# A change to a kernel

A Trainium2 kernel in raw Bass. Each change is traced through the code before it is run; then its result is given, and at the end why.

## The inputs

From the reference program:

~~~python
D_MODEL = 1024
BATCH = 1
SEQ = 256
DEPTH = 2
GROUP_WIDTH = D_MODEL // 2
D_MIX = 3 * GROUP_WIDTH
ATTN_HEADS = 4
ATTN_HEAD_DIM = GROUP_WIDTH // (2 * ATTN_HEADS)
Q_BLOCK = 128
SSD_HEAD_DIM = 64
SSD_HEADS = GROUP_WIDTH // SSD_HEAD_DIM
SSD_GROUPS = 2
SSD_STATE = 128
SSD_CONV = 4
SSD_CHUNK = 128
SSD_XBC = GROUP_WIDTH + 2 * SSD_GROUPS * SSD_STATE
SC_WIDTH = GROUP_WIDTH
SC_CONV = 3
D_FF = 2816
N_EXPERTS = 8
TOP_K = 2
D_FF_EXPERT = 3584
MOE_BLOCK = 256
EPS = 1e-6
QK_WIDTH = ATTN_HEADS * 2 * ATTN_HEAD_DIM
IN_WIDTHS = (QK_WIDTH, QK_WIDTH, ATTN_HEADS * 2 * ATTN_HEAD_DIM,
             GROUP_WIDTH, SSD_XBC, SSD_HEADS,
             SC_WIDTH, SC_WIDTH, SC_WIDTH)
IN_COLS = sum(IN_WIDTHS)
IN_SPLITS = tuple(int(v) for v in np.cumsum(IN_WIDTHS)[:-1])
kernel_name = 'hymba_style_diffattn_ssd_shortconv_moe'
~~~

The reference program's inputs, by name, type and shape:

~~~text
x: float32 [1, 256, 1024]
c: float32 [1, 1024]
w_mod: float32 [2, 1024, 6144]
b_mod: float32 [2, 6144]
norm_mix_pre: float32 [2, 1024]
norm_mix_post: float32 [2, 1024]
norm_ffn_pre: float32 [2, 1024]
norm_ffn_post: float32 [2, 1024]
w_in: float32 [2, 1024, 4616]
w_out: float32 [2, 1536, 1024]
lambda_qk: float32 [2, 4, 64]
attn_subln: float32 [2, 128]
ssd_conv_w: float32 [2, 4, 1024]
ssd_conv_b: float32 [2, 1024]
ssd_dt_bias: float32 [2, 8]
ssd_a_log: float32 [2, 8]
ssd_d: float32 [2, 8]
ssd_norm: float32 [2, 512]
sconv_w: float32 [2, 3, 512]
ffn_w1: float32 [1, 1024, 2816]
ffn_w3: float32 [1, 1024, 2816]
ffn_w2: float32 [1, 2816, 1024]
moe_router: float32 [1, 1024, 8]
moe_w1: float32 [1, 8, 1024, 3584]
moe_w3: float32 [1, 8, 1024, 3584]
moe_w2: float32 [1, 8, 3584, 1024]
~~~

## The kernel

This version passes the check below. Parts that the changes do not touch are left out, as marked.

~~~python
import math
from contextlib import ExitStack
import concourse.bass as bass
from concourse import mybir
ALU = mybir.AluOpType
ACT = mybir.ActivationFunctionType
AX = mybir.AxisListType
F32 = mybir.dt.float32
F32R = mybir.dt.float32r
I32 = mybir.dt.int32
U32 = mybir.dt.uint32
P = 128
# ... lines 13 to 16 left out
DEPTH = 2
# ... lines 18 to 26 left out
KT = D // P
# ... lines 28 to 55 left out
PARTS = 4
NMOD = 6 * PARTS
FIRST_MOD = 2 * PARTS
# ... lines 59 to 72 left out
    7: [("pt", 0), ("sc", 1), ("decay", 0)],
    8: [("pv", 0), ("pt", 1), ("sc", 2)],
    9: [("pv", 1), ("pt", 2), ("sc", 3), ("ssd", 0)],
    10: [("pv", 2), ("pt", 3), ("sc", 4), ("decay", 1)],
    11: [("pv", 3), ("pt", 4), ("sc", 5)],
    12: [("pv", 4), ("pt", 5), ("sc", 6), ("ssd", 1)],
    13: [("pv", 5), ("pt", 6), ("sc", 7)],
    14: [("pv", 6), ("pt", 7)],
    15: [("pv", 7)],
    17: [("attT", 0)],
}
BEHIND = {
    0: [("dt_sp", 0), ("conv", 0)], 1: [("conv_out", 0), ("conv", 1)], 2: [("conv_out", 1), ("cum_sub", 0), ("conv", 2)],
    3: [("conv_out", 2), ("conv", 3)], 4: [("conv_out", 3), ("tile", 0)],
    5: [("tok_out", 0)],
    6: [("exp", 0), ("pd", 0), ("tile", 1)],
    7: [("pt_out", 0), ("exp", 1), ("dec_exp", 0), ("pd", 1), ("dec_cb", 0), ("tile", 2)],
    8: [("pt_out", 1), ("pv_out", 0), ("exp", 2), ("pd", 2), ("tile", 3)],
    9: [("pt_out", 2), ("pv_out", 1), ("exp", 3), ("pd", 3), ("y", 0), ("tile", 4)],
    10: [("pt_out", 3), ("pv_out", 2), ("exp", 4), ("dec_exp", 1), ("pd", 4), ("dec_cb", 1), ("tile", 5)],
    11: [("pt_out", 4), ("pv_out", 3), ("exp", 5), ("pd", 5), ("tile", 6)],
    12: [("pt_out", 5), ("pv_out", 4), ("exp", 6), ("pd", 6), ("y", 1), ("tile", 7)],
    13: [("pt_out", 6), ("pv_out", 5), ("exp", 7), ("pd", 7), ("sconv", 0)],
    14: [("pt_out", 7), ("pv_out", 6), ("sconv_split", 0)],
    15: [("pv_out", 7), ("att_ss", 0), ("sconv", 1)],
    16: [("attnorm", 0), ("sconv_split", 1)],
    17: [("zy", 0), ("attmix", 0), ("ssdnorm", 0)],
}
WITHIN = {0: [("ssdn", 0), ("tile", 8)], 1: [("tile", 9)], 2: [("ssdT", 0), ("tile", 10)], 3: [("tile", 11)]}
# ... lines 102 to 113 stand in the diff
        small += [("S", "w1", c, 0), ("S", "w1", c, 1), ("S", "w3", c, 0), ("S", "w3", c, 1)]
        if c:
            small += [("S", "w2", c - 1, 0), ("S", "w2", c - 1, 1)]
    small += [("S", "w2", NSMALL * NCH - 1, 0), ("S", "w2", NSMALL * NCH - 1, 1)]
    slots = []
    for ch in range(NCH):
        behind = [4, 4 if ch == 0 else 5, 6, 6, 5, 4] if ch < NCH - 1 else [7, 7, 7, 7, 3, 0]
        for (kind, half), n in zip([("w1", 0), ("w1", 1), ("w3", 0), ("w3", 1), ("w2", 0), ("w2", 1)], behind):
            slots.append(("B", kind, ch, half))
            slots += small[:n]
            del small[:n]
    assert not small and len(slots) == G_SLOTS
    return slots
GROUP = group()
AT = {slot: g for g, slot in enumerate(GROUP)}
LAST_C = NSMALL * NCH - 1
def steps_at(*steps):
    table = {}
    for g, step in steps:
        table.setdefault(min(g, G_SLOTS - 1), []).append(step)
    return table
def s_at(c):
    return max(AT["S", "w3", c, 1], AT["S", "w2", c - 1, 1] if c else 0)
def b_at(ch):
    return AT["B", "w3", ch, 1] + 3
def sum_at(j):
    return AT["S", "w2", NCH * j + NCH - 1, 1]
def lag(c):
# ... lines 142 to 167 left out
def dve_rows(l, i):
    return [k for k in range(KT // PARTS) if k not in pe_rows(l, i)]
def starts(l, i):
    return not any(dve_rows(l, m) for m in range(i - i % PARTS, i))
def schedule():
    s = []
    staged = [DEPTH * (NOUT + len(WOUT_ORDER)) + 3 * NQ]
    def split(l=0):
        if staged[0]:
            staged[0] -= 1
            s.append(("split", l, 0))
    def sums(l, v):
        s.extend([("modcol", l, 2 * v), ("modcol", l, 2 * v + 1)])
    def mods(l, a, b):
        for i in range(a, b):
            if pe_rows(l, i):
                s.append(("pemod", l, i))
            if dve_rows(l, i):
                s.append(("mod", l, i))
    mods(0, 0, PARTS)
    s.append(("xn", 0, 0))
    s.append(("params", 0, 0))
    sums(0, 0)
    mods(0, PARTS, FIRST_MOD - 1)
    s.append(("pebias", 0, 0))
    mods(0, FIRST_MOD - 1, FIRST_MOD)
    s.append(("xnT", 0, 0))
    sums(0, 1)
    split()
    s.append(("modfin", 0, 0))
    for l in range(DEPTH):
        if l:
# ... lines 200 to 205 stand in the diff
                s.append(("mod",) + tiles[j] if name == "tile" else (name, l, j))
        for i in range(NOUT):
            if i == 0:
                for _ in range(1 if l else LEAD - 1):
                    split()
            s.append(("out", l, i))
            steps(BESIDE.get(i, []))
            split(l)
            if l == 0 and i == 0:
                s.append(("lam", 0, 0))
            s.extend(("modcol", l, 2 * v + half) for v, half in SUM_AT[l].get(i, []))
            steps(BEHIND.get(i, []))
            if i == max(SUM_AT[l]):
                s.append(("modfin", l, 1))
            if l and i == 14:
                steps([("tile", 8)])
# ... lines 222 to 241 stand in the diff
            whole = [tiles[m][0:1] + (tiles[m][1] // PARTS,) for m in range(PARTS - 1, len(tiles), PARTS)]
            made = summed = 0
            for q in range(NQ + 1):
                for step in (("up", q), ("gate", q), ("down", q - 1)):
                    if step[1] not in range(NQ):
                        continue
                    if step == ("down", NQ - 1):
                        s.append(("grow", l, 1))
                        s.append(("modfin", 1, 0))
                    s.append((step[0], l, step[1]))
# ... lines 252 to 258 stand in the diff
                        if summed == 2:
                            s.append(("modfin", 0, 3))
# ... lines 261 to 267 stand in the diff
WIDE = ["pre_mix", "post_mix", "pre_ffn", "post_ffn"]
RMS_OF = dict(pre_mix=D, ssd=GW // SG, attn=2 * HD, post_mix=D, pre_ffn=D, post_ffn=D)
def lam_init(layer):
    return 0.8 - 0.6 * math.exp(-0.3 * layer)
def build(nc, x, c, w_mod, b_mod, norm_mix_pre, norm_mix_post, norm_ffn_pre, norm_ffn_post,
          w_in, w_out, lambda_qk, attn_subln, ssd_conv_w, ssd_conv_b, ssd_dt_bias,
          ssd_a_log, ssd_d, ssd_norm, sconv_w, ffn_w1, ffn_w3, ffn_w2,
          moe_router, moe_w1, moe_w3, moe_w2, out):
    def k_rows(w, k0, nk, col, n):
        return w.rearrange("(t p) n -> p t n", p=P)[:, k0:k0 + nk, col:col + n]
    def out_slot(l, i):
        kind, half = OUTS[i]
        if kind in TOKEN_MAJOR:
            return k_rows(w_in[l], half * 4, 4, OFF[kind], 512)
        return k_rows(w_in[l], 0, KT, OFF[kind] + 256 * half, 256)
    def mod_tile(l, i):
        return k_rows(w_mod[l], KT // PARTS * (i % PARTS), KT // PARTS, D * (i // PARTS), D)
    SCHED = schedule()
    of_step = {"out": out_slot,
               "wout": lambda l, n: k_rows(w_out[l], 2 * WOUT_ORDER[n], 2, 0, D),
               "up": lambda l, q: k_rows(ffn_w1[0], 0, KT, q * 256, 256),
               "gate": lambda l, q: k_rows(ffn_w3[0], 0, KT, q * 256, 256),
               "down": lambda l, q: k_rows(ffn_w2[0], 2 * q, 2, 0, D)}
    staged_src = [of_step[name](l, i) for name, l, i in SCHED if name in of_step]
    ND = len(staged_src)
    staged_at = {step: k for k, step in enumerate(one for one in SCHED if one[0] in of_step)}
    stream = []
    stream_of, stream_of_mod, stream_of_pe = [], [], []
    for name, l, i in SCHED:
        if name in ("mod", "pemod"):
            if name == "pemod" or not pe_rows(l, i):
                stream.append([mod_tile(l, i), None, None])
            (stream_of_pe if name == "pemod" else stream_of_mod).append(len(stream) - 1)
            stream[-1][1 if name == "mod" else 2] = len(stream_of_pe if name == "pemod" else stream_of_mod)
        elif name == "split":
            stream.append([staged_src[len(stream_of)], None, None])
            stream_of.append(len(stream) - 1)
    NS = len(stream)
    used_by = {n: k + 1 for k, n in enumerate(stream_of)}
    assert len(stream_of) == ND and all(n in used_by for n in range(NS - RING, NS))
# ... lines 308 to 313 left out
    assert len(JOB) == JOB_SLOTS and JOB_SLOTS % MRING == 0 and G_SLOTS % MRING == 0 and JOB_SLOTS % JSTAGES == 0
# ... lines 315 to 324 left out
    with ExitStack() as ctx:
# ... lines 326 to 353 left out
        gcol = sb("gcol", [P, DEPTH, 2, KT])
# ... lines 355 to 357 left out
        ident = sb("ident", [P, P])
# ... lines 359 to 463 left out
        epick = m("epick", [P, NCOL, NE])
        larger = epick[:, 0:NE, :]
        ejobf = m("ejobf", [P, NCOL - 1])
        fold = m("fold", [P, SMALL])
        sx = m("sx", [P, KT, 2 * SMALL], F32R)
        def big(a):
            return a.rearrange("p (k n) -> p k n", k=4)[:, :, 0:BIG]
        m_big, a_big_hi, a_big_lo = big(m_act[:].rearrange("p t n -> p (t n)")), *[
            big(a[:].rearrange("p t k n -> p (t k n)")) for a in (a_hi, a_lo)]
        s_up, s_gate = gate_row[0:SMALL, :].rearrange("p (two n) -> p two n", two=2), gate_rows[0:SMALL, :, :]
        s_silu, s_act = m_silu[:, 0:FCH // 2], m_silu[:, FCH // 2:]
        s_sum, s_raw = y_back[:, 1, 0, :], y_back[:, 1, 1, :]
        b_sum = xn
        gsel = y_back[:, 1].rearrange("p t d -> p (t d)")[:, 0:(2 + NSMALL) * TT * P].rearrange(
            "p (j t n) -> p j t n", j=2 + NSMALL, t=TT)
        G_BIG2, G_BIG1, G_SMALL = 0, 1, 2
        njf = m("njf", [P, 1])
        FIRST_ROWS = (G_SMALL, G_BIG2, G_BIG1)
        LATER_ROWS = tuple(range(G_SMALL + 1, G_SMALL + NSMALL))
        ROWS_OF = FIRST_ROWS + LATER_ROWS
        def rows_n(j):
            return P if j < G_SMALL else SMALL
        def x_rows(j):
            n = ROWS_OF.index(j) % 3
            return (xg[:] if n == 0 else h_tok[:, n - 1, :])[0:rows_n(j)]
        h_rows = nc.dram_tensor("tokens", (SEQ, D), F32, kind="Internal").ap()
        y_rows = nc.dram_tensor("moe_rows", ((NCOL + 1) * P, D), F32, kind="Internal").ap()
        ps = ctx.enter_context(nc.psum_tensor("ps", [P, 8, 512], F32))
# ... lines 492 to 500 stand in the diff
        def whole_vector(n):
            l, v = n // 6, n % 6
            return 1 + max(k for k, (ll, i) in enumerate(mod_tiles) if (ll, i // PARTS) == (l, v))
        FIN_AT = {fin: n + 1 for n, fin in enumerate((l, i) for name, l, i in SCHED if name == "modfin")}
        PEB = 1
        SSDB = 3
        DTC, ACC, ALC, CBC = 0, 16, 32, 256
# ... lines 508 to 514 stand in the diff
        SUP, SGATE = 6, 7
        def ahead(job):
            return 0 if isinstance(job, int) else job * JOB_SLOTS + G_SLOTS
        def ahead_landed(job):
            return 0 if isinstance(job, int) else job * (16 * JOB_SLOTS // MRING) + 16 * G_SLOTS // MRING
        def moe_raw(i):
            p = i % MRING
            return ring[:, (NS + p) % RING, :] if p < RING else extra_raw[:]
        def moe_lo(i):
            p = i % MRING
            return ring_lo[:, (NS + p) % RING, :] if p < RING else extra_lo[:]
        def moe_landed(i):
            p = i % MRING
            n = (NS + p) % RING
            return (landed[n], 16 * (len(range(n, NS, RING)) + i // MRING + 1)) if p < RING else (
                extra_landed, 16 * (i // MRING + 1))
        PART = SLOT // 2
        def big_of(bank, f):
            return ps[:, bank + f, :].rearrange("p (k n) -> p k n", k=2)[:, :, 0:BIG]
        def small_cols(bank):
            return ps[:, bank, 0:FCH // 2]
        def parts_of(i, job=0):
            here = 0 if isinstance(job, int) else job * (2 * JOB_SLOTS) + 2 * G_SLOTS
            return [here + (ND + 2 * i + part + 1) for part in range(2)]
        def columns(part):
            return slice(part * PART, (part + 1) * PART)
        GD = ND + JOB_SLOTS
        landed = [sem(f"weights_landed{i}") for i in range(RING)]
        extra_landed = sem("extra_landed")
# ... lines 544 to 547 left out
        macc_ready = sem("macc_ready")
        mcol_done = sem("mcol_done")
# ... lines 550 to 562 left out
        mod_ready = sem("mod_ready")
        grow_done = sem("grow_done")
        grow_ready = sem("grow_ready")
# ... lines 566 to 720 left out
        def _(pool):
# ... lines 722 to 725 left out
            nc.gpsimd.memset(ident[:], 0.0)
            nc.gpsimd.drain()
            nc.gpsimd.affine_select(out=ident[:], in_=ident[:], compare_op=ALU.not_equal, fill=1.0,
# ... lines 729 to 760 left out
            assert len(cleared) == CLEARED
# ... lines 762 to 847 left out
        def _(act):
# ... lines 849 to 872 left out
            nc.scalar.copy(ident_r[:], ident[:])
# ... lines 874 to 900 left out
            for name, l, i in SCHED:
# ... lines 902 to 922 left out
                elif name == "norm":
                    n = 2 * l + i
                    act.wait_ge(mod_ready, FIN_AT[(l, 0) if i == 0 else LAST_FIN[l]])
# ... lines 926 to 959 left out
                elif name == "dec_exp":
                    act.wait_ge(row_done, 2 * l + i + 1)
                    for h in range(SH):
                        last = nc.scalar.activation(decay[:, h, :], pair(4)[:, h * P:(h + 1) * P], ACT.Exp,
# ... lines 964 to 1005 left out
                elif name == "ssdT":
                    act.wait_ge(ssdT, l + 1)
                    for j in range(4):
                        last = nc.scalar.activation(h_hi[:, 4 + j, :], pair(4)[:, j * SEQ:(j + 1) * SEQ], ACT.Identity,
# ... lines 1010 to 1012 left out
                elif name == "grow":
# ... lines 1014 to 1016 left out
                    nc.scalar.copy((gate_row if i == 0 else gate_last if l else gate_ffn)[:],
                                   pair(grow_bank(l, i))).then_inc(grow_ready, 1)
                elif name == "post":
                    if (l, i) == (0, 1):
                        act.wait_ge(rows_cleared, 16 * CLEARED)
                    for t in range(TT):
# ... lines 1023 to 1026 left out
                        square_block(l, ("post_mix", "post_ffn")[i], t, pair(4 * i + 2 * t))
# ... lines 1028 to 1068 left out
            def expert(job, first):
# ... lines 1070 to 1083 left out
                if not first:
                    act.wait_ge(st_used, ahead(job) + (ND + 1))
                    act.wait_ge(y_free, job + 1)
                    nc.scalar.copy(y_e[:], pair(YB)).then_inc(ye_out, 1)
# ... lines 1088 to 1111 left out
            for g in range(G_SLOTS):
# ... lines 1113 to 1117 left out
                for step, c in GROUP_ACT.get(g, ()):
                    if step == "y0":
                        act.wait_ge(st_used, GD)
                        act.wait_ge(y_free, 1)
                        nc.scalar.copy(y_e[:], pair(YB)).then_inc(ye_out, 1)
# ... lines 1123 to 1148 left out
                    elif step == "raw":
# ... lines 1150 to 1152 left out
                        nc.scalar.copy(s_raw, pair(YB)).then_inc(sraw_ready, 1)
                    elif step == "sum":
# ... lines 1155 to 1157 left out
                        nc.scalar.copy(s_sum[0:SMALL, :], pair(YB)[0:SMALL, :]).then_inc(ssum_out, 1)
# ... lines 1159 to 1183 left out
        def _(dve):
            nc.vector.memset(praw[:], 0.0).then_inc(zeroed, 1)
            def per_head(a):
                return a.unsqueeze(2).to_broadcast([P, SH, SP_])
# ... lines 1188 to 1223 left out
            def post_norm(l, s):
                name = ("post_mix", "post_ffn")[s]
                dve.wait_ge(grow_ready, 2 * l + s + 1)
                for t in range(TT):
                    dve.wait_ge(xs_ready, block_of(l, name, t))
                    gated(t, pair(4 * s + 2 * t), gate_ffn if s else gate_row)
# ... lines 1230 to 1232 left out
            for name, l, i in SCHED:
# ... lines 1234 to 1241 left out
                elif name == "mod":
                    n = stream_of_mod[n_macc]
                    vector = 6 * l + i // PARTS
                    dve.wait_ge(landed[n % RING], 16 * (n // RING + 1))
                    if i % PARTS == 0 and vector >= 2:
                        dve.wait_ge(mcol_done, 2 * (vector - 1))
                    w = ring[:, n % RING, :].rearrange("p (k n) -> p k n", k=KT // PARTS)
                    acc = macc[vector % 2][:]
                    for k in dve_rows(l, i):
                        kt = KT // PARTS * (i % PARTS) + k
# ... lines 1252 to 1259 left out
                elif name == "modfin":
                    first, end = FINS[l, i]
# ... lines 1262 to 1264 left out
                    nc.vector.tensor_tensor(modc[:, l, a:b], ps[:, mod_bank(l, first), a:b], bias, ALU.add)
                    nc.vector.drain()
                    for s, (pre, post) in enumerate((("pre_mix", "post_mix"), ("pre_ffn", "post_ffn"))):
# ... lines 1268 to 1271 left out
                        if a <= o + 2 * KT < b:
                            nc.vector.tensor_tensor(gcol[:, l, s], modc[:, l, o + 2 * KT:o + 3 * KT],
                                                    cols(1, GAIN[post] + KT * l, KT), ALU.mult)
                    nc.vector.drain().then_inc(mod_ready, 1)
# ... lines 1276 to 1317 left out
                elif name == "dt_sp":
                    dve.wait_ge(dt_mm, l + 1)
                    bias = small[:, DT_BIAS, SH * l:SH * (l + 1)].unsqueeze(1).to_broadcast([P, TT, SH])
# ... lines 1321 to 1346 left out
                    an = aexp[:, SH * l:SH * (l + 1)].unsqueeze(1).to_broadcast([P, TT, SH])
# ... lines 1348 to 1366 left out
                elif name == "dec_cb":
                    dve.wait_ge(dec_ready, 2 * l + i + 1)
                    for g in range(SG):
                        cb = ps[:, SSDB, CBC + g * P:CBC + (g + 1) * P].unsqueeze(1).to_broadcast([P, 4, P])
# ... lines 1371 to 1386 left out
                elif name == "ssdn":
                    r = rq(l, "ssd")
                    dve.wait_ge(rstd_ready, 2 * l + 2)
                    for t in range(TT):
                        rs = rstd[:, r, t * SG:(t + 1) * SG].unsqueeze(2).to_broadcast([P, SG, 256])
# ... lines 1392 to 1416 left out
                elif name == "sc":
# ... lines 1418 to 1424 left out
                    mk = maskq[:].rearrange("p a n -> p (a n)")[:, SEQ - n:SEQ].unsqueeze(1).to_broadcast([P, 2, n])
# ... lines 1426 to 1445 left out
                elif name == "attnorm":
                    r = rq(l, "attn")
                    dve.wait_ge(rstd_ready, 2 * l + 1)
                    for t in range(TT):
                        rs = rstd[:, r, t * HEADS:(t + 1) * HEADS].unsqueeze(2).to_broadcast([P, HEADS, P])
# ... lines 1451 to 1461 left out
                elif name == "ssdT":
                    for j in range(4):
                        if j % 2 == 0:
                            dve.wait_ge(mixh_ready, 6 * l + 5 + j // 2)
                        last = nc.vector.scalar_tensor_tensor(out=h_lo[:, 4 + j, :], in0=pair(4)[:, j * SEQ:(j + 1) * SEQ],
# ... lines 1467 to 1536 left out
            nc.vector.tensor_tensor(fold[:], ident[:, 0:SMALL], ident[:, SMALL:], ALU.add)
# ... lines 1538 to 1543 left out
            def ranks():
# ... lines 1545 to 1549 left out
                nc.vector.tensor_tensor(larger[:], key[:].unsqueeze(1).to_broadcast([P, NE, NE]),
                                        key[:].unsqueeze(2).to_broadcast([P, NE, NE]), ALU.is_gt)
# ... lines 1552 to 1567 left out
            def more_jobs():
# ... lines 1569 to 1583 left out
                nc.vector.tensor_tensor(epick[:], ohk[:], iota[:, 0:NE].unsqueeze(1).to_broadcast([P, NCOL, NE]), ALU.mult)
                nc.vector.tensor_tensor(pick[:, 0, new], ohk[:, new], cap[:].unsqueeze(1).to_broadcast([P, EXTRA, NE]), ALU.mult)
# ... lines 1586 to 1592 left out
            def by_column(table, by_expert):
                nc.vector.memset(table[:, :, NCOL:], 0.0)
                for t in range(TT):
                    nc.vector.tensor_tensor(pick[:, t], by_expert[:, t, :].unsqueeze(1).to_broadcast([P, NCOL, NE]),
# ... lines 1597 to 1600 left out
            def places_by_column():
                by_column(mskj, msk)
                by_column(posj, pose)
                nc.vector.tensor_tensor(posj[:, :, 0:NCOL], posj[:, :, 0:NCOL],
                                        shift[:].unsqueeze(1).to_broadcast([P, TT, NCOL]), ALU.subtract)
# ... lines 1606 to 1622 left out
            def back_rows():
# ... lines 1624 to 1636 left out
                nc.vector.tensor_tensor(row_of[:], pose[:], cap[:].unsqueeze(1).to_broadcast([P, TT, NE]), ALU.is_ge)
# ... lines 1638 to 1642 left out
                nc.vector.tensor_tensor(row_of[:], row_of[:], far[:].unsqueeze(1).to_broadcast([P, TT, NE]), ALU.mult)
# ... lines 1644 to 1646 left out
                nc.vector.tensor_tensor(row_of[:], row_of[:], base[:].unsqueeze(1).to_broadcast([P, TT, NE]), ALU.add)
# ... lines 1648 to 1710 left out
            for g in range(G_SLOTS):
# ... lines 1712 to 1715 left out
                for step, c in GROUP_DVE.get(g, ()):
# ... lines 1717 to 1739 left out
                    elif step == "bsum":
                        for n_half, t in enumerate(half_order(c)):
# ... lines 1742 to 1745 left out
                            part, total = pair(2 - 2 * t)[0:HALF_BIG, :], b_sum[0:HALF_BIG, t, :]
# ... lines 1747 to 1772 left out
            def to_tokens(t):
                dve.wait_ge(back_done, t + 1)
                nc.vector.tensor_tensor(y_moe[:, t, :], pair(2 * t), y_moe[:, t, :], ALU.add)
                nc.vector.drain().then_inc(ysub_done, 1)
            to_tokens(0)
            dve.wait_ge(grow_ready, 2 * DEPTH)
# ... lines 1779 to 1784 left out
        def _(pe):
# ... lines 1786 to 1793 left out
            mm = nc.tensor.matmul
            def product(dst, left, right, start, stop):
                (lh, ll), (rh, rl) = left, right
                mm(dst, lh, rh, start=start, stop=False)
                mm(dst, lh, rl, start=False, stop=False)
                return mm(dst, ll, rh, start=False, stop=stop)
            def first_product(n, dst, wh, wl):
                for k in range(KT):
                    if k % 2 == 0:
                        pe.wait_ge(hh_ready, 4 * n + k // 2 + 1)
                    mm(dst, wh[:, k, 0:P], h_hi[:, k, :], start=(k == 0), stop=False)
                    mm(dst, wl[:, k, 0:P], h_hi[:, k, :], start=False, stop=False)
                for k in range(KT):
                    if k % 2 == 0:
                        pe.wait_ge(hl_ready, 4 * n + k // 2 + 1)
                    mm(dst, wh[:, k, 0:P], h_lo[:, k, :], start=False, stop=(k == KT - 1))
# ... lines 1810 to 1813 left out
                if tile < 4:
                    return att_hi[:, tile, s], att_lo[:, tile, s]
                if tile >= 8:
                    return sc_hi[:, tile - 8, s], sc_lo[:, tile - 8, s]
                return h_hi[:, tile, s], h_lo[:, tile, s]
            def blocks_last(by_block):
                pairs = [(t, k) for k in range(2) for t in range(TT)]
                return sorted(pairs) if by_block else pairs
            def keep_busy(bank, n):
                for _ in range(n):
                    mm(ps[:, bank, :], ident_r[:], mask_r[:].unsqueeze(1).to_broadcast([P, 4, P]), start=True, stop=True)
            n_pemod = 0
            for name, l, i in SCHED:
                if name == "pemod":
                    n = stream_of_pe[n_pemod]
                    n_pemod += 1
                    pe.wait_ge(c_ready, 1)
                    pe.wait_ge(landed[n % RING], 16 * (n // RING + 1))
                    w = ring[:, n % RING, :].rearrange("p (k n) -> p k n", k=KT // PARTS)
                    o = KT * (i // PARTS)
                    for j in range(KT):
                        for k in pe_rows(l, i):
                            kt = KT // PARTS * (i % PARTS) + k
                            last = mm(ps[:, PEB, o + j:o + j + 1], w[:, k, j * P:(j + 1) * P],
                                      c_act[:, kt:kt + 1], start=(k == pe_rows(l, i)[0]), stop=(k == pe_rows(l, i)[-1]))
                    last.then_inc(pe_mod_done, 1)
                elif name == "modcol":
                    v = i // 2
                    if (l, i) == (0, 2 * FINS[0, 1][0]):
# ... lines 1843 to 1849 stand in the diff
                        last = mm(ps[:, mod_bank(l, v), KT * v + j:KT * v + j + 1],
                                  macc[(6 * l + v) % 2][:, j * P:(j + 1) * P], ones[:, 0:1], start=True, stop=True)
                    last.then_inc(mcol_done, 1)
                elif name == "params":
                    pe.wait_ge(par_landed, 14 * 16)
                    for j in range(3):
                        last = nc.tensor.transpose(ps[:, SSDB, j * P:(j + 1) * P], praw[:, j, :], ident[:])
                    last.then_inc(parT, 1)
# ... lines 1858 to 1871 stand in the diff
                            for j in range(2):
                                kt = 2 * g + j
                                last = nc.tensor.transpose(
                                    ps[:, norm_bank(l, i, g), j * SEQ + t * P:j * SEQ + (t + 1) * P],
                                    xn[:, t, kt * P:(kt + 1) * P], ident[:])
                            if t == TT - 1:
                                last.then_inc(xnT_ready, 1)
                    if n == 0:
                        pe.wait_ge(keep_ready, 1)
                        keep_busy(0, 7)
                elif name == "norm":
                    n = 2 * l + i
                    if n < 3:
                        keep_busy(0 if n == 2 else 1, (5, 2, 2)[n])
                elif name == "out":
                    kind, half = OUTS[i]
                    n = NOUT * l + i
                    if kind in TOKEN_MAJOR:
                        if half == 0 and n:
                            pe.wait_ge(proj_out, n)
                        wh, wl = weights(l, name, i)
                        for t in range(TT):
                            for k in range(4):
                                kt = 4 * half + k
                                s = slice(t * P, (t + 1) * P)
                                last = product(ps[:, t, :], (h_hi[:, kt, s], h_lo[:, kt, s]), (wh[:, k, :], wl[:, k, :]),
                                               kt == 0, kt == KT - 1)
                        last.then_inc(st_used, 1)
                    else:
                        if n >= 2:
                            pe.wait_ge(proj_out, n - 1)
                        wh, wl = weights(l, name, i)
                        for j in range(2):
                            if i == 0 and j == 0:
                                first_product(2 * l, ps[:, 0, 0:SEQ], wh, wl)
                                continue
                            s = slice(j * P, (j + 1) * P)
                            for k in range(KT):
                                last = product(ps[:, i % 2, j * SEQ:(j + 1) * SEQ], (wh[:, k, s], wl[:, k, s]),
                                               (h_hi[:, k, :], h_lo[:, k, :]), k == 0, k == KT - 1)
# ... lines 1912 to 1917 stand in the diff
                                      start=(k == 0), stop=(k == KT - 1))
                    last.then_inc(dt_mm, 1)
                elif name == "cum":
                    pe.wait_ge(dt_ready, l + 1)
                    for t in range(TT):
                        mm(ps[:, SSDB, ACC + SH * t:ACC + SH * (t + 1)], upper[:], dA[:, t, :], start=True, stop=True)
                    mm(ps[:, SSDB, ALC:ALC + SH], ones[:], dA[:, 0, :], start=True, stop=True).then_inc(cum_done, 1)
                elif name == "tok":
                    pe.wait_ge(conv_done, 4 * l + 4)
                    for t in range(TT):
                        for j in range(4):
                            nc.tensor.transpose(ps[:, 4 + t, j * P:(j + 1) * P], convT[:, j, t * P:(t + 1) * P], ident[:])
                    pe.wait_ge(cum_sub, l + 1)
                    for g in range(SG):
                        last = nc.tensor.transpose(ps[:, SSDB, CBC + g * P:CBC + (g + 1) * P], convT[:, 4 + g, 0:P], ident[:])
                    last.then_inc(tok_done, 1)
                elif name == "decay":
                    if i == 0:
                        pe.wait_ge(tok_act, l + 1)
                        pe.wait_ge(xdt_ready, l + 1)
                    else:
                        pe.wait_ge(y_out, 2 * l + 1)
                        pe.wait_ge(state_ready, l + 1)
                    for b in range(2):
                        mm(ps[:, 4 + b, :], ident_r[:], mask_r[:].unsqueeze(1).to_broadcast([P, 4, P]), start=True, stop=False)
                        for h in range(4):
                            mm(ps[:, 4 + b, h * P:(h + 1) * P], dA[:, i, 4 * b + h:4 * b + h + 1].to_broadcast([P, P]),
                               upper[:], start=False, stop=(h == 3))
                    for g in range(SG):
                        last = mm(ps[:, SSDB, CBC + g * P:CBC + (g + 1) * P], convT[:, 4 + g, i * P:(i + 1) * P],
                                  convT[:, 6 + g, i * P:(i + 1) * P], start=True, stop=True)
                    last.then_inc(row_done, 1)
                elif name == "ssd":
                    pe.wait_ge(mt_ready, 2 * l + i + 1)
                    for h in range(SH):
                        mm(ps[:, 4, h * SP_:(h + 1) * SP_], decay[:, h, :], xdt[:, i, h * SP_:(h + 1) * SP_],
                           start=True, stop=True)
                    for g in range(SG):
                        w = slice(g * 256, (g + 1) * 256)
                        if i == 0:
                            last = mm(ps[:, 5, w], b_tok[:, g, :], xdte[:, w], start=True, stop=True)
                        else:
                            last = mm(ps[:, 5, w], convT[:, 6 + g, P:2 * P], prev[:, w], start=True, stop=True)
                    last.then_inc(y_done, 1)
                elif name == "ssdT":
                    pe.wait_ge(vn_ready, l + 1)
                    for j in range(4):
                        for t in range(TT):
                            last = nc.tensor.transpose(pair(4)[:, j * SEQ + t * P:j * SEQ + (t + 1) * P],
                                                       ytok[:, t, j * P:(j + 1) * P], ident[:])
                    last.then_inc(ssdT, 1)
                elif name == "sc":
# ... lines 1970 to 1975 left out
                    for m in range(2):
                        o = slice(m * HD, (m + 1) * HD)
                        if m:
                            nc.tensor.drain()
                        last = mm(ps[:, 6, m * SEQ:m * SEQ + n], qT[o, h, t * P:(t + 1) * P], kT[o, h, 0:n],
                                  start=True, stop=True)
                    last.then_inc(sc_done, 1)
                elif name == "pt":
                    pe.wait_ge(pd_ready, NU * l + i + 1)
                    for k in range(i % TT + 1):
                        last = nc.tensor.transpose(ps[:, 7, k * P:(k + 1) * P], pd[:, i % 2, k * P:(k + 1) * P], ident[:])
                    last.then_inc(pt_done, 1)
                elif name == "pv":
                    h, t = i // TT, i % TT
                    pe.wait_ge(pt_ready, NU * l + i + 1)
                    if i == 0:
                        pe.wait_ge(proj_out, NOUT * l + NOUT_V)
                    if NU * l + i >= 1:
                        pe.wait_ge(pv_out, NU * l + i)
                    for k in range(t + 1):
                        last = mm(ps[:, 7, 256:384], ptT[:, i % 2, k * P:(k + 1) * P], v_tok[:, k, h * P:(h + 1) * P],
                                  start=(k == 0), stop=(k == t))
                    last.then_inc(pv_done, 1)
                elif name == "attT":
                    pe.wait_ge(on_ready, l + 1)
                    for t in range(TT):
                        for h in range(HEADS):
                            last = nc.tensor.transpose(ps[:, 6 + t, h * P:(h + 1) * P], o_tok[:, t, h * P:(h + 1) * P], ident[:])
# ... lines 2004 to 2019 stand in the diff
                    if i == 0:
                        pe.wait_ge(mod_ready, FIN_AT[l, 1])
                        pe.wait_ge(mt_ready, 2 * l + 2)
                    pe.wait_ge(mixl_ready, 4 * l + MIX_STEP[i])
                    wh, wl = weights(l, name, i)
                    for t, k in sorted(blocks_last(True), reverse=True) if i == 0 else blocks_last(i == 5):
                        if i == 0 and (t, k) == (0, 1):
                            pe.wait_ge(proj_out, NOUT * (l + 1))
                        for half in range(2):
                            s = slice(half * 512, (half + 1) * 512)
                            last = product(ps[:, 2 * t + half, :], mix_parts(2 * r + k, t), (wh[:, k, s], wl[:, k, s]),
                                           i == 0 and k == 1, i == 5 and k == 1)
                        if i == 5 and (t, k) == (0, 1):
                            last.then_inc(y_first, 1)
                    last.then_inc(st_used, 1)
                elif name in ("up", "gate"):
                    b = 0 if name == "up" else 1
                    if i:
                        pe.wait_ge(f_ac if b else f_sl, i)
                    wh, wl = weights(l, name, i)
                    for j in range(2):
                        if i == 0 and b == 0 and j == 0:
                            first_product(2 * l + 1, ps[:, 0, 0:SEQ], wh, wl)
                            continue
                        s = slice(j * P, (j + 1) * P)
                        for k in range(KT):
                            last = product(ps[:, b, j * SEQ:(j + 1) * SEQ], (wh[:, k, s], wl[:, k, s]),
                                           (h_hi[:, k, :], h_lo[:, k, :]), k == 0, k == KT - 1)
# ... lines 2048 to 2060 left out
            for k in range(KT):
                if k % 2 == 0:
                    pe.wait_ge((hT_ready, hTa_ready)[k // 2 % 2], 2 * (2 * DEPTH - 1) + k // 4 + 1)
                for t in range(TT):
                    last = mm(ps[:, LGB + t, 0:NE], hT[:, k, t * P:(t + 1) * P], wrt[:, k, :],
                              start=(k == 0), stop=(k == KT - 1))
            last.then_inc(lg_done, 1)
            def to_tokens(g):
                for k in range(4):
                    last = nc.tensor.transpose(ps[:, 4 + g % 2, k * P:(k + 1) * P],
                                               hT[:, (g % 2) * 4 + k, (g // 2) * P:(g // 2 + 1) * P], ident[:])
# ... lines 2072 to 2077 left out
            mm(ps[:, RB, 24:40], ones[:], msk[:, 0, :].unsqueeze(1).to_broadcast([P, TT, NE]), start=True, stop=False,
               skip_group_check=True)
            mm(ps[:, RB, 16:32], strict[:], msk[:].rearrange("p t e -> p (t e)"), start=False, stop=False, skip_group_check=True)
            mm(ps[:, RB, 32:40], ones[:], msk[:, 1, :], start=False, stop=True, skip_group_check=True).then_inc(pos_done, 1)
            pe.wait_ge(htok_h, 2)
            to_tokens(3)
            def places(job):
                pe.wait_ge(sel_ready, job + 1)
                for t in range(TT):
                    last = mm(ps[:, IDXB, 0:1], sel[:, t, :], tok_id[:, t:t + 1], start=(t == 0), stop=(t == TT - 1))
                last.then_inc(pos_ready, 1)
            def group_places(group, n):
                pe.wait_ge(gsel_ready, n)
                for j in group:
                    for t in range(TT):
                        last = mm(ps[0:rows_n(j), IDXB, j:j + 1], gsel[:, j, t, 0:rows_n(j)], tok_id[:, t:t + 1],
                                  start=(t == 0), stop=(t == TT - 1), skip_group_check=True)
                last.then_inc(gidx_done, 1)
            def gather_small(j, bank):
                pe.wait_ge(g_landed[G_SMALL + j], 16)
                for kt in range(KT):
                    last = nc.tensor.transpose(ps[:, bank, kt * SMALL:(kt + 1) * SMALL],
                                               x_rows(G_SMALL + j)[:, kt * P:(kt + 1) * P], ident[0:SMALL, 0:SMALL])
                last.then_inc(gx_done, 1)
            def gather_big(j):
                pe.wait_ge(g_landed[j], 16)
                for g in range(2):
                    for k in range(4):
                        kt = 4 * g + k
                        last = nc.tensor.transpose(ps[:, XB[g], k * P:(k + 1) * P], x_rows(j)[:, kt * P:(kt + 1) * P], ident[:])
                    last.then_inc(gx_done, 1)
            def gather(job, banks=XB):
                pe.wait_ge(xg_landed, job * 16)
                for g in range(2):
                    for k in range(4):
                        kt = 4 * g + k
                        last = nc.tensor.transpose(ps[:, banks[g], k * P:(k + 1) * P], xg[:, kt * P:(kt + 1) * P], ident[:])
                    last.then_inc(xt_done, 1)
            pe.wait_ge(sel_ready, 1)
            for g in range(2):
                pe.wait_ge(htok_h, 3 + g)
                for k in range(4):
                    kt = 4 * g + k
                    for t in range(TT):
                        last = mm(ps[:, XB[g], k * P:(k + 1) * P], h_tok[:, t, kt * P:(kt + 1) * P], sel[:, t, :],
                                  start=(t == 0), stop=(t == TT - 1))
                last.then_inc(xt_done, 1)
            def both(bank, left, rh, rl, start, stop):
                if not stop:
                    mm(ps[:, bank, :], left, rh, start=start, stop=False)
                last = mm(ps[0:SMALL, bank, :], left[:, 0:SMALL], rl, start=False, stop=False)
                return mm(ps[:, bank, :], left, rh, start=False, stop=True) if stop else last
            def small_transposes(bank, rows):
                for k in range(4):
                    for part in range(2):
                        last = mm(ps[:, bank, k * SMALL:(k + 1) * SMALL], rows[:, part, k * P:(k + 1) * P],
                                  ident[0:SMALL, 0:SMALL], start=(part == 0), stop=(part == 1), is_transpose=True)
                return last
            def expert(job, first=False):
                slot = [0]
                def job_weights(kind):
                    i = slot[0]
                    assert JOB[i][0] == kind
# ... lines 2141 to 2144 left out
                def transpose(ch):
                    pe.wait_ge(m_ac, job * NCH + (ch + 1))
                    for k in range(4):
                        last = nc.tensor.transpose(ps[:, TPB, k * P:(k + 1) * P], m_act[:, ch % 2, k * P:(k + 1) * P], ident[:])
                    last.then_inc(m_tp, 1)
# ... lines 2150 to 2199 left out
            for g, (who, kind, c, h) in enumerate(GROUP):
# ... lines 2201 to 2206 left out
                if who == "B" and kind != "w2":
                    if c and h == 0:
                        pe.wait_ge(b_out, TT * c)
                    for k in range(4):
# ... lines 2211 to 2214 left out
                        for f in range(4):
                            dst = big_of(0 if kind == "w1" else 2, f // 2)[:, f % 2].rearrange("p (t n) -> p t n", t=TT)
                            cols = slice(f * P, (f + 1) * P)
                            mm(dst, wh[:, k, cols], x_hi, start=(kt == 0 and f % 2 == 0), stop=False, skip_group_check=True)
                            mm(dst, wh[:, k, cols], x_lo, start=False, stop=False, skip_group_check=True)
                            last = mm(dst, wl[:, k, cols], x_hi, start=False, stop=(kt == KT - 1), skip_group_check=True)
# ... lines 2221 to 2268 left out
                for step, c in GROUP_PE.get(g, ()):
# ... lines 2270 to 2278 left out
                    elif step == "sum":
                        pe.wait_ge(sraw_ready, c + 1)
                        for half in range(2):
                            last = mm(ps[0:SMALL, YB + half, :], fold[:], s_raw[:, half * 512:(half + 1) * 512],
# ... lines 2283 to 2291 left out
            for t in range(TT):
                last = nc.tensor.transpose(ps[:, IDXB, t * P:(t + 1) * P], sel[:, t, :], ident[:])
# ... lines 2294 to 2298 left out
            for t in range(TT):
                for half in range(2):
                    last = mm(ps[:, 2 * t + half, :], selT[:, t, :], y_e[:, half * 512:(half + 1) * 512],
# ... lines 2302 to 2308 left out
def kernel(**inputs):
# ... lines 2310 to 2315 left out
    for name in _INS:
        a = _np.ascontiguousarray(inputs[name])
        arrays[f"in_{name}_dram"] = a
        args.append(nc.dram_tensor(f"in_{name}_dram", a.shape, _mybir.dt.from_np(a.dtype), kind="ExternalInput").ap())
    for i, (shape, dtype) in enumerate(_OUTS):
        dt = _mybir.dt.from_np(_np.dtype(dtype))
        args.append(nc.dram_tensor(f"out_{i}_dram", shape, dt, kind="ExternalOutput").ap())
# ... lines 2323 to 2325 left out
~~~

## The check

Each version is built for the chip and then run in the instruction-level simulator with its race detector on. The run must end, and the outputs must be finite and agree with the reference within bounds. A version can fail by a data race, a semaphore race, a deadlock, NaN or inf, wrong values, a read of memory that it has not written, or a refusal by the build. The simulator fills memory that was never written with NaN and refuses most reads of bytes that still belong to an earlier tile.

## Change 1, to the kernel above

~~~diff
--- before.py
+++ after.py
@@ -102,12 +102,11 @@
 TILES = {"mix0": [(0, i) for i in range(8, 20)],
          "ffn": [(0, i) for i in range(20, 24)] + [(1, i) for i in range(15)],
          "mix1": [(1, i) for i in range(15, 24)]}
-LATE = (0, 4)
+LATE = {(0, 4): 6, (1, 2): 3, (1, 5): 6}
 SUM_AT = {0: {11: [(2, 0)], 12: [(2, 1)], 14: [(3, 0)], 15: [(3, 1)]},
-          1: {7: [(3, 0)], 8: [(3, 1)], 11: [(4, 0)], 12: [(4, 1)], 16: [(5, 0), (5, 1)]}}
-LATE_SUM_AT = 4
+          1: {7: [(3, 0)], 8: [(3, 1)], 11: [(4, 0)], 12: [(4, 1)]}}
 FINS = {(0, 0): (0, 2), (0, 1): (2, 4), (0, 2): (4, 5), (0, 3): (5, 6),
-        (1, 0): (0, 3), (1, 1): (3, 6)}
+        (1, 0): (0, 2), (1, 3): (2, 3), (1, 1): (3, 5), (1, 2): (5, 6)}
 def group():
     small = []
     for c in range(NSMALL * NCH):
@@ -200,6 +199,8 @@
             s.append(("xn", l, 0))
             s.append(("xnT", l, 0))
         s.append(("norm", l, 0))
+        if l:
+            s.append(("modfin", l, 3))
         tiles = TILES["mix%d" % l]
         def steps(names):
             for name, j in names:
@@ -222,20 +223,18 @@
         for n in range(len(WOUT_ORDER)):
             if n == 5:
                 s.append(("grow", l, 0))
-                if l:
-                    s.append(("grow", l, 1))
             s.append(("wout", l, n))
             if n < len(WOUT_ORDER) - 1:
                 split(l)
-            if l == 0 and n == LATE_SUM_AT:
-                sums(*LATE)
             steps(one for one in WITHIN.get(n, []) if one[0] != "tile" or l == 0)
-        if l == 0:
-            s.append(("modfin", l, 2))
+        sums(l, 5 if l else 4)
         s.append(("post", l, 0))
+        s.append(("modfin", l, 2))
         s.append(("xn", l, 1))
         s.append(("xnT", l, 1))
         s.append(("norm", l, 1))
+        if l:
+            s.append(("grow", l, 1))
         split(l)
         if l == 0:
             tiles = TILES["ffn"]
@@ -252,7 +251,7 @@
                     if step != ("down", NQ - 1):
                         split(l)
                     done = 3 * q + ("up", "gate", "down").index(step[0])
-                    if summed < 2 * len(whole) and done >= 5 * (PARTS * (summed // 2) + PARTS - 1) // 3 + 3 + summed % 2:
+                    if summed < 2 * len(whole) - 2 and done >= 5 * (PARTS * (summed // 2) + PARTS - 1) // 3 + 3 + summed % 2:
                         v = whole[summed // 2]
                         s.append(("modcol", v[0], 2 * v[1] + summed % 2))
                         summed += 1
@@ -261,7 +260,8 @@
                     if made < len(tiles) and done >= 5 * made // 3:
                         s.append(("mod",) + tiles[made])
                         made += 1
-            assert summed == 2 * len(whole) and made == len(tiles)
+            assert summed == 2 * len(whole) - 2 and made == len(tiles)
+            sums(*whole[-1])
             s.append(("post", l, 1))
     return s
 RMS = ["pre_mix", "ssd", "attn", "post_mix", "pre_ffn", "post_ffn"]
@@ -492,9 +492,7 @@
         def pair(b):
             return ps[:, b:b + 2, :].rearrange("p b n -> p (b n)")
         def mod_bank(l, v):
-            if (l, v) == LATE:
-                return 6
-            return 3 if l and v < FINS[1, 0][1] else 2
+            return LATE[l, v] if (l, v) in LATE else 3 if l and v < FINS[1, 0][1] else 2
         mod_order = [(l, i) for name, l, i in SCHED if name == "modcol"]
         assert mod_order == [(l, i) for l in range(DEPTH) for i in range(12)]
         mod_tiles = [(l, i) for name, l, i in SCHED if name == "mod"]
@@ -508,7 +506,7 @@
         def norm_bank(l, s, g):
             return (1, 2, 4, 5)[g] if (l, s) == (1, 0) else 4 + g
         def grow_bank(l, i):
-            return 4 if i == 0 else 6 if l else 0
+            return 4 if i == 0 else 0
         LGB, RB = 2, 3
         UPB, GATEB, TPB, YB = 0, 1, 2, 4
         XB, IDXB = [3, 6], 7
@@ -1843,7 +1841,7 @@
                         pe.wait_ge(mod_ready, 1)
                     if (l, i) == (0, 2 * FINS[0, 3][0]):
                         pe.wait_ge(x_ready, TT)
-                    if (l, v) == LATE:
+                    if mod_bank(l, v) == 6:
                         pe.wait_ge(mixl_ready, 4 * l + 3)
                     pe.wait_ge(macc_ready, whole_vector(6 * l + v))
                     for j in range(4 * (i % 2), 4 * (i % 2) + 4):
@@ -1858,14 +1856,14 @@
                 elif name == "xnT":
                     n = 2 * l + i
                     if i == 1:
-                        pe.wait_ge(grow_ready, 4 if l else 1)
+                        pe.wait_ge(grow_ready, 3 if l else 1)
                     elif l:
                         pe.wait_ge(grow_ready, 2)
                     for t in range(TT):
                         if n:
                             if n == 2:
                                 pe.wait_ge(mod_ready, FIN_AT[1, 0])
-                            keep_busy(0 if t or n == 2 else 7, 4 if t else 18)
+                            keep_busy(0 if t or n == 2 else 7, 4 if t else 9)
                         for g in range(4):
                             if g % 2 == 0:
                                 pe.wait_ge(xn_ready, 2 * (TT * n + t) + g // 2 + 1)
@@ -1912,6 +1910,8 @@
                         last.then_inc(st_used, 1)
                 elif name == "dt":
                     pe.wait_ge(wdt_landed[l], 16)
+                    if l:
+                        pe.wait_ge(mod_ready, FIN_AT[1, 3])
                     for t in range(TT):
                         for k in range(KT):
                             last = mm(ps[:, SSDB, DTC + SH * t:DTC + SH * (t + 1)], hT[:, k, t * P:(t + 1) * P], wdt[:, l, k, :],
@@ -2004,16 +2004,16 @@
                     last.then_inc(attT, 1)
                 elif name == "grow":
                     if i == 0:
-                        pe.wait_ge(mod_ready, FIN_AT[(0, 1) if l == 0 else (1, 0)])
+                        pe.wait_ge(mod_ready, FIN_AT[(0, 1) if l == 0 else (1, 3)])
                         pe.wait_ge(mixl_ready, 4 * l + 4)
                     elif l == 0:
                         pe.wait_ge(mod_ready, FIN_AT[0, 3])
                         pe.wait_ge(f_ac, NQ)
                     else:
-                        pe.wait_ge(mod_ready, FIN_AT[1, 1])
+                        pe.wait_ge(mod_ready, FIN_AT[1, 2])
                     for j in range(KT):
-                        last = mm(pair(grow_bank(l, i))[:, j * P:(j + 1) * P], gcol[:, l, i, j:j + 1].to_broadcast([P, P]),
-                                  ident[:], start=True, stop=True)
+                        last = nc.tensor.transpose(pair(grow_bank(l, i))[:, j * P:(j + 1) * P],
+                                                   gcol[:, l, i, j:j + 1].to_broadcast([P, P]), ident[:])
                     last.then_inc(grow_done, 1)
                 elif name == "wout":
                     r = WOUT_ORDER[i]
~~~

### Trace

**1. Hunks in order.**
- H1: `LATE` becomes a map, (0,4)→bank 6, (1,2)→bank 3, (1,5)→bank 6. `SUM_AT[1]` loses (5,0),(5,1). `FINS` gains (1,3), (1,2); (1,0)=(0,2), (1,1)=(3,5).
- H2: `modfin(1,3)` after `norm(1,0)`.
- H3: `grow(1,1)` moves behind `norm(1,1)`; `sums(l, 5 if l else 4)` before `post`, `modfin(l,2)` after it.
- H4, H5: the last vector of `whole` is summed after the ffn loop.
- H6: `mod_bank` uses `LATE`.
- H7: `grow_bank(1,1)` goes from 6 to 0 (banks 0, 1).
- H8: `mixl_ready` wait for bank 6 sums.
- H9: `xnT` waits `grow_ready` 3 for l=1; `keep_busy` 18→9.
- H10: `dt` waits `FIN_AT[1,3]`.
- H11: `grow` waits changed; matmul becomes transpose.

**2. Counts.** New `modfin` order: (0,0)=1, (0,1)=2, (0,2)=3, (0,3)=4, (1,0)=5, (1,3)=6, (1,1)=7, (1,2)=8. `max(SUM_AT[1])` is now 12. `tiles[m]` for m=3,7,11,15 gives `whole` = (0,5),(1,0),(1,1),(1,2). In the loop 6 halves are summed; the last needs `done >= 5*11//3+3+1 = 22`. With NQ = 2816/256 = 11, the last `down` has done=32, so vectors (1,0),(1,1) precede `modfin(1,0)`. `mod_order` stays sorted: (1,2) after the loop, 3 at i=7,8, 4 at i=11,12, 5 after `wout`. The asserts hold. `grow_ready` order: (0,0)=1, (0,1)=2, (1,0)=3, (1,1)=4, matching the new wait 3 and the final `2 * DEPTH`.

**3. `LAST_FIN`.** ACT `norm` waits `FIN_AT[LAST_FIN[l]]` for i=1. Its definition is left out and the diff does not touch it. For l=1 vectors 3, 4 finish at (1,1), earlier than before. For l=0 `modfin(0,2)` precedes `xn(0,1)` on DVE. No circular wait shows.

**4. `macc` reuse.** DVE `mod` with `i % PARTS == 0` waits `mcol_done >= 2*(vector-1)`.
- Tile (1,16), vector 10, waits 18, the sums of vector 8=(1,2), now issued on PE after the ffn loop. `mix1` tile 1 runs at i=6 of layer 1, later.
- Tile (1,12), vector 9, waits 16, sums through (1,1); `made`=16 needs done≥26, after 22.
- Tile (1,20), vector 11, waits 20, sums at i=7,8; it is tile 5 at i=10.
- Tile (0,20), vector 5, needs 8, long met. Tile (1,0), vector 6, needs 10, the sums of (0,4), issued before `post(0,0)`.

None of these blocks.

**5. Sums (1,2) into bank 3, columns 16:24.** Does DVE still read bank 3? `modfin(1,0)` reads `ps[:, 3, 0:16]` and now sits earlier than these PE writes; before, all bank 3 sums preceded it. The Trainium skill, page "PSUM — Partial Sum Buffer", states that two engines on one bank and quadrant collide even at disjoint columns. The printed waits in `modcol` are `mod_ready >= 1`, `x_ready`, `mixl_ready` (bank 6 only) and `macc_ready`. `macc_ready` for vector (1,2) comes from tile (1,11), `made`=15, done≥25, which precedes `modfin(1,0)` on DVE, so it does not order the read.

**6. Indirect order for step 5.** Before these sums on PE lie `grow(0,1)` and `down(10)`. `grow(0,1)` waits `mod_ready >= 4` and `f_ac >= NQ`, neither implying value 5. `down(10)` calls `weights`, whose waits are left out. The schedule before it: `gate(10)` at done=31, its `split`, possibly a `mod` (tile 18 needs done≥30, already made), then `grow(0,1)`, `modfin(1,0)`, `down(10)`. The split of the `down(10)` weights is issued at or before that point, ahead of `modfin(1,0)`. What remains is the DVE work of the `down` step, or of `gate(10)`. In loop order q=10 runs up 10, gate 10, down 9; q=11 runs only down 10. If DVE makes `f_lo` under its `gate` step, it precedes `modfin(1,0)`; if under `down`, it follows and PE's wait for it orders the sums. Lines 2048–2060 and the DVE ffn steps are left out.

**7. The old code's evidence on step 6.** PE `xnT` has `if n == 2: pe.wait_ge(mod_ready, FIN_AT[1, 0])` before `keep_busy(0, ...)`, and `norm_bank(1,0)` = 1,2,4,5 avoids bank 3. That wait comes after the new sums. It sits behind `xn_ready`-free `keep_busy`, and no bank 3 write follows there, so it was needed for a different reason or is a guard; it shows only that value 5 was awaited explicitly later. On printed lines, nothing orders `modfin(1,0)`'s read of bank 3 before the writes at columns 16:24. The bytes are disjoint (0:16 against 16:24), so only a bank conflict is in question. `down(10)` is 2×2×2×3 long matmuls between them, but time is not order.

**8. Reader of (1,2).** `modfin(1,3)` waits in left-out lines, by `FINS` presumably on `mcol_done`. The next bank 3 writer is `dt` (SSDB=3): `pe.wait_ge(mod_ready, FIN_AT[1, 3])` closes it. `grow(1,0)` reads `gcol[:,1,0]`, written by `modfin(1,3)`, and waits 6. Sums of vectors 3, 4 use bank 2, since `v < 2` fails.

**9. Bank 6 sums.** (0,4) and (1,5) wait `mixl_ready >= 4l+3`, and `grow(l,0)` already waited 4l+4. `wout` writes banks 0–3, `grow` banks 4–5. The read by `modfin(l,2)` follows `post` on DVE. `xnT(l,1)` writes banks 4..7 after `xn_ready`, raised under the `xn` step, which follows `modfin(l,2)` in the schedule; `drain().then_inc(mod_ready)` completes the read first on DVE. `keep_busy(7, 9)` touches bank 7 only. Whether the half with g=2 (bank 6) is signalled by DVE is in left-out lines; the `xn` position after `modfin(0,2)` is as before.

**10. `grow(1,1)` into banks 0, 1.** It waits `mod_ready >= 8`, raised after `post(1,0)` on DVE read `pair(0)`, `pair(2)`; ACT's squares precede those through `xs_ready`. `keep_busy(0)` is same-engine. ACT then copies `pair(0)` to `gate_last`. The next PE writers include the router into banks 2, 3 and `to_tokens` into banks 4, 5; the first into banks 0, 1 is the first expert, `UPB, GATEB = 0, 1`. No printed PE wait on `grow_ready >= 4` remains. ACT runs the copy before its expert work, and the expert's matmuls need `weights`-type splits and `xt` evacuation from ACT or DVE; those lines are left out. An order through ACT is likely, as the copy precedes all MoE steps there.

**11. Transpose.** Input is a zero-step broadcast [128,128] of fp32 `gcol`, identity `ident` fp32, output fp32 PSUM, 128 columns inside one bank. out[p,f] = in[f,p] = `gcol[f]`, the same as the matmul `lhsT.T @ ident`. The Trainium skill, page "TensorE: Matmul & The Clock Gate", describes a transpose as a matmul of data with identity; on zero-step transpose operands the Trainium skill does not say.

**12. Weighing.** Counts, values and waits close. The one gap on printed lines is step 5: PE writes bank 3 after `modfin(1,0)` reads it, with no printed wait on `mod_ready >= 5`; the H8 wait covers bank 6 alone. It closes only if `down(10)` waits on a DVE signal issued under the `down` step. Step 10 is a smaller, later risk. The forecast is a bank 3 conflict between DVE and PE, with a pass the close alternative.

Verdict before the run: it fails with a data race (chance of passing: 45 in 100).

### Result

The version failed with a data race.

~~~text
PsumBankConflict: PSUM bank conflict (core 0): DVE READ(ps) and the earlier PE WRITE(ps) both use PSUM bank 3, partitions 0-31, and nothing orders them: the earlier instruction is PE instruction #2528 and engine DVE is only synchronized with PE instructions through #2495.
Prior Instruction I-11440 :  PE Matmult wait:S[macc_ready]>=35 out=[dt.float32@ps_set+1552:[[4096, 128], [1, 1]]] in=[dt.float32@ones_set:[[128, 128], [1, 1]], dt.float32@gate_last_set:[[1024, 128], [1, 128]]] start_tensor_calc=True stop_tensor_calc=True tile_size=(128, 128) tile_position=(0, 0) 
Current Instruction I-5980 : DVE TensorTensor wait:S[mcol_done]>=16 out=[dt.float32@modc_set+48:[[96, 128], [1, 16]]] in=[dt.float32@ps_set+1536:[[4096, 128], [1, 16]], dt.float32@pcol_set+56:[[384, 128], [1, 16]]] op=AluOpType.add 
~~~

## Trying a fix

Step 5 found it: PE's `macc_ready>=35` sum writes `ps_set+1552`, bank 3 column 16, while DVE's `mcol_done>=16` read in `modfin(1,0)` starts at 1536. PE must await that `modfin`. Step 10's copy out of banks 0 and 1 likewise lost its printed `grow_ready` wait.

~~~diff
--- before.py
+++ after.py
@@ -1842,4 +1842,6 @@
                     if (l, i) == (0, 2 * FINS[0, 3][0]):
                         pe.wait_ge(x_ready, TT)
+                    if (l, i) == (1, 2 * FINS[1, 3][0]):
+                        pe.wait_ge(mod_ready, FIN_AT[1, 0])
                     if mod_bank(l, v) == 6:
                         pe.wait_ge(mixl_ready, 4 * l + 3)
@@ -2114,4 +2116,5 @@
                         last = nc.tensor.transpose(ps[:, banks[g], k * P:(k + 1) * P], xg[:, kt * P:(kt + 1) * P], ident[:])
                     last.then_inc(xt_done, 1)
+            pe.wait_ge(grow_ready, 2 * DEPTH)
             pe.wait_ge(sel_ready, 1)
             for g in range(2):
~~~

`mod_ready >= 5` follows the drained bank 3 read, and `modfin(1,0)` needs only the 16 halves PE has already summed, so no cycle arises. `grow_ready >= 4` comes from an ACT copy that needs PE's earlier `grow(1,1)`. Neither wait changes a count. The remaining risk is a later conflict hidden by the first, around bank 6 in layer 1 or the moved `grow(1,1)`; a pass is the likelier outcome. Chance of passing: 83 in 100.

The patched version passed the check.

The pass confirms that the two waits together order the kernel for the check; it was not run on a chip. `pe.wait_ge(mod_ready, FIN_AT[1, 0])` cures the fault and gives up overlap of the moved sums with the DVE read. `pe.wait_ge(grow_ready, 2 * DEPTH)` guarded against a guess at left-out lines: it may add more order than needed, and no run tested it alone. No other printed place clearly needs mending.

## Why change 1 failed

The rule is in the message and in the Trainium skill, page "PSUM — Partial Sum Buffer": two engines must not use one bank and quadrant at once, even at disjoint columns. Before the change, `(1, 0): (0, 3)` placed all bank 3 sums before the read, likely awaited through `mcol_done`.

On a chip an overlap would raise `PSUM_COLLISION` and mostly corrupt the read; whether the timing allows one is not run.

The trace in hindsight. Step 5 decided it, naming the pair, bank and columns. The result settles step 6's doubt, which rested on left-out lines: `down(10)` supplies no order. Step 2's "the last `down` has done=32" is false: `done` is computed from the loop's `q`, so it is 32 at `down(9)` and 35 at `down(10)`; the conclusion that step 2 draws from it still holds. Step 6's list of the schedule leaves out `down(9)`, which stands between `gate(10)` and `grow(0,1)`. Step 7's "no bank 3 write follows there" holds only inside `xnT`: `dt` writes `SSDB` = 3 later, as step 8 says. Its "sits behind" is false: the printed wait stands before `keep_busy`. Step 8's guess was about `modfin(1,3)`; the message shows the `mcol_done` wait only for `modfin(1,0)`. Step 10's second risk, `grow(1,1)` in banks 0, 1, rested on left-out lines; the failing run stopped before it, and the patched version adds a wait there. Steps 3 and 9 also rested on left-out lines.

To carry over. When a step that accesses a PSUM bank is moved past another engine's access to the same bank and quadrant, find the wait that orders the later access after the earlier one's completion. Disjoint columns and work queued in between do not count as order.
